# A change to a kernel

A Trainium2 kernel in Tile for eight cores. Each change is traced through the code before it is run; then its result is given, and at the end why.

## The inputs

From the reference program:

~~~python
D_MODEL = 1024
BATCH = 1
SEQ = 256
DEPTH = 2
N_MIXERS = 2
N_HEADS = 16
HEAD_DIM = D_MODEL // N_HEADS
MOBA_BLOCK = 256
MOBA_TOPK = 3
Q_CHUNK = 128
POOL_WINDOWS = (2, 4, 8, 16)
N_POOL_GROUPS = len(POOL_WINDOWS)
POOL_GROUP_DIM = D_MODEL // N_POOL_GROUPS
D_FF = ((8 * D_MODEL // 3 + 127) // 128) * 128
N_ATTN_LAYERS = (DEPTH + N_MIXERS - 1) // N_MIXERS
N_POOL_LAYERS = DEPTH // N_MIXERS
EPS = 1e-6
NEG = -1e30
kernel_name = "hybrid_moba_pool_macaron"
_drawn_inputs = setup_float32
def setup_float32(seed: int = 0) -> dict:
    key = jax.random.key(0)
    ks = jax.random.split(key, 11)
    f32 = jnp.float32
    x = jax.random.normal(ks[0], (BATCH, SEQ, D_MODEL), f32)
    ln_gains = 1.0 + 0.02 * jax.random.normal(ks[1], (DEPTH, 3, D_MODEL), f32)
    ffn_w_gate = jax.random.normal(ks[2], (DEPTH, 2, D_MODEL, D_FF), f32) * D_MODEL ** -0.5
    ffn_w_up = jax.random.normal(ks[3], (DEPTH, 2, D_MODEL, D_FF), f32) * D_MODEL ** -0.5
    ffn_w_down = jax.random.normal(ks[4], (DEPTH, 2, D_FF, D_MODEL), f32) * D_FF ** -0.5
    attn_w_qkv = jax.random.normal(ks[5], (N_ATTN_LAYERS, D_MODEL, 3 * D_MODEL), f32) * D_MODEL ** -0.5
    attn_w_o = jax.random.normal(ks[6], (N_ATTN_LAYERS, D_MODEL, D_MODEL), f32) * D_MODEL ** -0.5
    pool_w = jax.random.normal(ks[7], (N_POOL_LAYERS, N_POOL_GROUPS, POOL_GROUP_DIM, POOL_GROUP_DIM), f32) * POOL_GROUP_DIM ** -0.5
    pool_scale = 1.0 + 0.1 * jax.random.normal(ks[8], (N_POOL_LAYERS, D_MODEL), f32)
    final_gain = 1.0 + 0.02 * jax.random.normal(ks[9], (D_MODEL,), f32)
    return {"x": x, "ln_gains": ln_gains, "ffn_w_gate": ffn_w_gate, "ffn_w_up": ffn_w_up,
            "ffn_w_down": ffn_w_down, "attn_w_qkv": attn_w_qkv, "attn_w_o": attn_w_o,
            "pool_w": pool_w, "pool_scale": pool_scale, "final_gain": final_gain}
def setup_float32(seed=0):
    import zlib
    import numpy as np
    out = dict(_drawn_inputs(seed))
    spreads = {}
    factors = {}
    for name, (base, spread) in spreads.items():
        noise = np.random.default_rng([zlib.crc32(name.encode()), seed]).standard_normal(out[name].shape)
        drawn = base * np.exp(spread * noise) if base else spread * noise
        out[name] = __import__('jax').numpy.asarray(drawn.astype(out[name].dtype))
    for name, factor in factors.items():
        out[name] = (out[name] * factor).astype(out[name].dtype)
    return out
def setup_inputs():
    return {k: jnp.asarray(v).astype(jnp.bfloat16) for k, v in setup_float32(0).items()}
~~~

## The kernel

This version passes the check below.

~~~python
import numpy as np
from concourse import mybir
import concourse.bass as bass
AX = ("core_a", "core_b", "hbm")
D, S, DFF, F = 1024, 256, 2816, 352
EPS = 1e-6
BF = mybir.dt.bfloat16
FP = mybir.dt.float32
ACT = mybir.ActivationFunctionType
ALU = mybir.AluOpType
ENG = mybir.EngineType
def input_shard_spec():
    return {
        "ffn_w_gate": (None, None, None, AX),
        "ffn_w_up": (None, None, None, AX),
        "ffn_w_down": (None, None, AX, None),
        "attn_w_o": (None, None, AX),
        "pool_w": (None, ("core_a", "core_b"), None, "hbm"),
        "pool_scale": (None, AX),
        "final_gain": (AX,),
    }
def _dist_table():
    q = np.arange(128)[:, None]
    k = np.arange(256)[None, :]
    dist = 128 + q - k
    return np.where(dist >= 0, dist, 1e30).astype(np.float32)
def _slope_table():
    t = np.zeros((8, 128, 2), np.float32)
    for c in range(8):
        for i in range(2):
            t[c, :, i] = -8 * np.float32(2.0 ** (-8.0 * (2 * c + i + 1) / 16))
    return t
def _pool_table(np_bf):
    t = np.arange(128)[:, None]
    tp = np.arange(128)[None, :]
    out = np.zeros((8, 128, 3, 128), np.float32)
    for c in range(8):
        w = (2, 4, 8, 16)[c // 2]
        d = tp - t
        inwin = (d >= 0) & (d < w)
        out[c, :, 0, :] = np.where(inwin, 1.0 / np.minimum(tp + 1, w), 0.0) - (d == 0)
        out[c, :, 1, :] = np.where(inwin, 1.0 / w, 0.0) - (d == 0)
        d2 = d + 128
        out[c, :, 2, :] = np.where((d2 >= 0) & (d2 < w), 1.0 / w, 0.0)
    return out.astype(np_bf)
def kernel(tc, ins, outs):
    nc = tc.nc
    np_bf = mybir.dt.np(BF) if hasattr(mybir.dt, "np") else None
    if np_bf is None:
        import ml_dtypes
        np_bf = ml_dtypes.bfloat16
    ident_np = np.eye(128, dtype=np.float32)
    t_dist = nc.inline_tensor(_dist_table().astype(np_bf), name="dist_tab")
    t_slope = nc.inline_tensor(_slope_table(), name="slope_tab")
    t_pool = nc.inline_tensor(_pool_table(np_bf), name="pool_tab")
    t_idb = nc.inline_tensor(np.concatenate([ident_np, 0.5 * ident_np], 1).astype(np_bf), name="ident_tab")
    t_idf = nc.inline_tensor(ident_np, name="identf_tab")
    out = outs[0]
    with tc.sbuf_pool(name="sb", bufs=1) as sb, tc.psum_pool(name="ps", bufs=1) as ps:
        cnt = [0]
        ROT = dict(snd=3, s=1, pr=2, dgs=2, ptb=2, o=2, sq=2, xg=4, res=4, resg=4, dg=2, rb=4, gs=2, sl=2, s2=2, a=2,
                   ms=4, vb=2, rc=4, ot=2, sf=2, junk=2, lss=2, lq=1, ssrow=4, raw=2)
        def T(shape, dt, nm):
            cnt[0] += 1
            if nm in ROT:
                return sb.tile(shape, dt, name=f"{nm}_{cnt[0]}", tag=nm, bufs=ROT[nm])
            return sb.tile(shape, dt, name=f"{nm}_{cnt[0]}")
        def P(shape, tag, dt=FP, bufs=1):
            cnt[0] += 1
            return ps.tile(shape, dt, name=f"p{tag}_{cnt[0]}", tag=tag, bufs=bufs)
        idb = T([128, 256], BF, "idb")
        idf = T([128, 128], FP, "idf")
        ident, halfid = idb[:, 0:128], idb[:, 128:256]
        onesf = T([128, 128], FP, "onesf")
        onesb = T([128, 1], BF, "onesb")
        mhalf = T([128, 1], FP, "mhalf")
        ones8 = T([8, 128], BF, "ones8")
        ones1 = T([1, 128], BF, "ones1")
        xt = [T([128, 1024], BF, "xt") for _ in range(2)]
        x0 = [T([128, 8, 128], BF, "x0") for _ in range(2)]
        g0row = T([8, 128], BF, "g0row")
        g0 = T([128, 8], FP, "g0")
        sqj = T([128, 1024], BF, "sqj")
        grow = T([6, 128], BF, "grow")
        prow = T([1, 128], BF, "prow")
        wz = T([128, 512], BF, "wz")
        warm = T([128, 1], FP, "warm")
        gfrow = T([1, 128], BF, "gfrow")
        gcol = T([128, 8], FP, "gcol")
        psg = T([128, 1], FP, "psg")
        pscol = T([128, 1], FP, "pscol")
        gfb = T([128, 128], FP, "gfb")
        alibi = T([128, 2, 256], FP, "alibi")
        dist = T([128, 256], BF, "dist")
        slope = T([128, 2], FP, "slope")
        pmat = T([128, 3, 128], BF, "pmat")
        wg = [T([128, 8, F], BF, f"wg{f}") for f in range(4)]
        wu = [T([128, 8, F], BF, f"wu{f}") for f in range(4)]
        wd = [T([128, 3, 1024], BF, f"wd{f}") for f in range(4)]
        wqkv = T([128, 8, 3, 128], BF, "wqkv")
        wo = T([128, 8, 128], BF, "wo")
        wpool = T([128, 2, 128], BF, "wpool")
        RX = [x0] + [[T([128, 8, 128], BF, f"rx{n}") for _ in range(2)] for n in range(1, 6)]
        RS = [None] + [[T([8, 128], BF, f"rs{n}") for _ in range(2)] for n in range(1, 6)]
        RA = [[T([128, 8, 128], BF, f"ra{n}") for _ in range(2)] for n in range(3)]
        RO = [T([128, 8, 128], BF, "ro") for _ in range(2)]
        RL = [[T([128, 8, w], BF, "rl") for _ in range(128 // w)] for w in (128, 64)]
        RF = [[T([128, 8, w], BF, "rf") for _ in range(128 // w)] for w in (128, 64)]
        RQ = [T([128, 8 * (128 // w) + 1], FP, "rq") for w in (128, 64)]
        recvs = [t[:] for g in RX[1:] + RS[1:] + RA + RL + RF for t in g] + [t[:] for t in RO] + [t[:, 0:t.shape[1] - 1] for t in RQ]
        nc.vector.memset(wz[:], 0.0)
        nc.vector.memset(mhalf[:], -0.5)
        dma = nc.sync.dma_start
        dma(out=xt[0][:], in_=ins["x"][0, 0:128, :])
        nc.scalar.dma_start(out=idb[:], in_=t_idb[:, :])
        nc.scalar.dma_start(out=g0row[:], in_=ins["ln_gains"][0, 0].rearrange("(k p) -> k p", k=8))
        nc.scalar.activation(out=warm[:], in_=mhalf[:], func=ACT.Silu)
        def ffn_loads(f):
            l, i = f // 2, f % 2
            g = ins["ffn_w_gate"][l, i].rearrange("(k p) f -> p k f", p=128)
            u = ins["ffn_w_up"][l, i].rearrange("(k p) f -> p k f", p=128)
            r = []
            for w, src in ((wg[f], g), (wu[f], u)):
                for q in range(4):
                    r.append((w[:, 2 * q:2 * q + 2, 0:F], src[:, 2 * q:2 * q + 2, :]))
            for kt in range(3):
                n = 128 if kt < 2 else 96
                r.append((wd[f][0:n, kt, :], ins["ffn_w_down"][l, i, kt * 128:kt * 128 + n, :]))
            return r
        lq = ffn_loads(0)
        for d, src in lq[0:4]:
            dma(out=d, in_=src)
        dma(out=xt[1][:], in_=ins["x"][0, 128:256, :])
        for d, src in lq[4:]:
            dma(out=d, in_=src)
        pid = nc.sync.partition_id()
        dma(out=grow[:], in_=ins["ln_gains"][:, :, bass.ds(pid * 128, 128)].rearrange("l i f -> (l i) f"))
        dma(out=dist[:], in_=t_dist[:, :])
        dma(out=slope[:], in_=t_slope[bass.ds(pid, 1)].rearrange("o p a -> (o p) a"))
        wq_src = ins["attn_w_qkv"][0].rearrange("(k p) f -> p k f", p=128)
        lq = []
        for j in range(3):
            for q in range(2):
                lq.append((wqkv[:, 4 * q:4 * q + 4, j, :], wq_src[:, 4 * q:4 * q + 4, bass.ds(pid * 128 + j * 1024, 128)]))
        wo_src = ins["attn_w_o"][0].rearrange("(k p) f -> p k f", p=128)
        for q in range(2):
            lq.append((wo[:, 4 * q:4 * q + 4, :], wo_src[:, 4 * q:4 * q + 4, :]))
        lq += ffn_loads(1)
        lq.append((prow[:], ins["pool_scale"][:, :]))
        lq += ffn_loads(2)
        lq.append((wpool[:], ins["pool_w"][0, 0].rearrange("(k p) f -> p k f", p=128)))
        lq.append((pmat[:], t_pool[bass.ds(pid, 1)].rearrange("o p a b -> (o p) a b")))
        lq.append((gfrow[:], ins["final_gain"][:].unsqueeze(0)))
        lq += ffn_loads(3)
        sync_dep = mybir.DependencyInfo(mybir.DependencyClass.Sync, mybir.DependencyReason.DATA)
        last_mm = [None]
        for d, src in lq[:3]:
            dma(out=d, in_=src)
        lq = lq[3:]
        def pump(n=1):
            while n > 0 and lq:
                if lq:
                    d, src = lq.pop(0)
                    n -= 0 if d.shape[0] == 1 else 1
                    li = dma(out=d, in_=src)
                    if last_mm[0] is not None:
                        tc.add_manual_dep(li.ins, last_mm[0].ins.name, sync_dep, reason="paced load")
        nc.vector.memset(onesb[:], 1.0)
        for t in RQ:
            nc.gpsimd.memset(t[:, t.shape[1] - 1:t.shape[1]], EPS)
        nc.vector.memset(onesf[:], 1.0)
        nc.vector.memset(ones8[:], 1.0)
        nc.vector.memset(ones1[:], 1.0)
        nc.vector.tensor_copy(out=idf[:], in_=ident)
        groups = [list(range(8))]
        with tc.collective(replica_groups=groups, shared_outs=recvs, sems=40) as cc, \
                tc.manual_schedule(engines={ENG.PE, ENG.Activation, ENG.DVE, ENG.Pool}):
            pid_pe = nc.tensor.partition_id()
            own = nc.tensor.snap(pid_pe * 128)
            grp2 = nc.tensor.snap((pid_pe // 2) * 2)
            sem_i = [0]
            def bcast(dst, src, **kw):
                s = cc.sems[sem_i[0]]
                sem_i[0] += 1
                inc = cc.remote_dma_broadcast_einops(dst, src, remote_sem=s, **kw)
                cc.wait_inc(s, inc, acquire=[dst])
            res = [None, None]
            resg = [None, None]
            rcol = [None, None]
            rbc = [None, None]
            sqt = [None, None]
            def square(h):
                sq = T([128, 128], BF, "sq")
                nc.scalar.activation(out=sq[:], in_=res[h][:], func=ACT.Square, scale=1.0 / 32)
                sqt[h] = sq
            def publish(n, h, on_dve=False):
                p = P([1, 128], "m", bufs=2)
                last_mm[0] = nc.tensor.matmul(p[:], lhsT=onesb[:], rhs=sqt[h][:], start=True, stop=True)
                row = T([1, 128], BF, "ssrow")
                if on_dve:
                    nc.vector.tensor_copy(out=row[:], in_=p[:])
                else:
                    nc.scalar.activation(out=row[:], in_=p[:], func=ACT.Copy)
                bcast(RS[n][h][:], row[:], repeat="R p f -> S (R p) f")
            def new_x(n, h, p, col, addg):
                xg = T([128, 128], BF, "xg")
                nc.vector.scalar_tensor_tensor(out=xg[:], in0=p, scalar=col, in1=addg, op0=ALU.mult, op1=ALU.add)
                bcast(RX[n][h][:], xg[:], repeat="R p f -> S p R f")
            def prep_resg(n, h):
                rg = T([128, 128], FP, "resg")
                nc.scalar.activation(out=rg[:], in_=res[h][:], func=ACT.Copy, scale=gcol[:, n:n + 1])
                resg[h] = rg
            def start_ss(h):
                ss = T([128, 1], FP, "ms")
                nc.scalar.activation(out=sqj[:], in_=xt[h][:], func=ACT.Square, scale=1.0 / 32, accum_out=ss[:])
                return ss
            def start_t(h):
                ps = []
                for q, tag in enumerate(("d2", "s", "m", "m")):
                    p = P([128, 2, 128], tag, dt=BF, bufs=2 if tag == "m" else 1)
                    for k in range(2):
                        c = (q * 2 + k) * 128
                        nc.tensor.transpose(p[:, k, :], xt[h][:, c:c + 128], ident)
                    ps.append(p)
                return ps
            def start_e(h, q, p, on_act=False):
                if on_act:
                    for k in range(2):
                        nc.scalar.activation(out=x0[h][:, 2 * q + k, :], in_=p[:, k, :], func=ACT.Copy, scale=g0[:, 2 * q + k:2 * q + k + 1])
                else:
                    nc.vector.tensor_tensor(out=x0[h][:, 2 * q:2 * q + 2, :], in0=p[:], in1=g0[:, 2 * q:2 * q + 2].unsqueeze(2).to_broadcast([128, 2, 128]), op=ALU.mult)
            def start_res(h):
                p = P([128, 128], "m", dt=BF, bufs=2)
                nc.tensor.transpose(p[:], xt[h][:, bass.ds(own, 128)], ident)
                r = T([128, 128], FP, "res")
                nc.vector.tensor_copy(out=r[:], in_=p[:])
                res[h] = r
            def to_rstd(h, src):
                v = T([128, 1], FP, "ms")
                nc.vector.tensor_scalar(out=v[:], in0=src, scalar1=EPS, scalar2=None, op0=ALU.add)
                rc = T([128, 1], FP, "rc")
                nc.gpsimd.tensor_tensor(out=rc[:], in0=v[:], in1=mhalf[:], op=ALU.pow)
                rcol[h] = rc
            def rstd(n, h):
                p = P([128, 1], "m", bufs=2)
                nc.tensor.matmul(p[:], lhsT=RS[n][h][:], rhs=onesb[0:8, :], start=True, stop=True)
                to_rstd(h, p[:])
            def ffn_gu(f, n, h, first=False, pumps=(3, 0), pre=None, within={}, preh={}, on_dve=(1,), late=False):
                x = RX[n][h]
                G = P([128, F], "g")
                sl = T([128, F], BF, "sl")
                at_ = T([128, F], BF, "gs")
                a = T([128, 3, 128], BF, "a")
                def mm(dst, w, ks, lo, hi):
                    for k in ks:
                        last_mm[0] = nc.tensor.matmul(dst, lhsT=x[:, k, :], rhs=w[:, k, lo:hi], start=k == 0, stop=k == 7)
                def gate():
                    nc.scalar.activation(out=sl[:], in_=G[:], func=ACT.Silu, scale=rcol[h][:])
                def hidden(m, src):
                    lo, hi = m * 128, min(F, m * 128 + 128)
                    nc.vector.scalar_tensor_tensor(out=at_[:, lo:hi], in0=src[:, 0:hi - lo], scalar=rcol[h][:], in1=sl[:, lo:hi], op0=ALU.mult, op1=ALU.mult)
                def turn(m):
                    lo, hi = m * 128, min(F, m * 128 + 128)
                    p = P([128, 128], ("m", "d2", "m")[m], dt=BF, bufs=(2, 1, 2)[m])
                    nc.tensor.transpose(p[0:hi - lo, :], at_[:, lo:hi], ident)
                    if m in on_dve:
                        nc.vector.tensor_copy(out=a[0:hi - lo, m, :], in_=p[0:hi - lo, :])
                    else:
                        nc.scalar.activation(out=a[0:hi - lo, m, :], in_=p[0:hi - lo, :], func=ACT.Copy)
                todo = [lambda: turn(0), lambda: turn(1), lambda: turn(2)]
                if first:
                    mm(G[:], wg[f], range(8), 0, F)
                    gate()
                    ts = start_t(1)
                    for q in range(4):
                        start_e(1, q, ts[q], on_act=q > 1)
                    U = [P([128, 128], t) for t in ("u", "d1", "d0")]
                    for k in range(8):
                        for m in range(3):
                            hi = min(F, m * 128 + 128)
                            mm(U[m][:, 0:hi - m * 128], wu[f], (k,), m * 128, hi)
                    for m in range(3):
                        hidden(m, U[m])
                    yield a, todo
                    return
                for k in range(8):
                    mm(G[:], wg[f], (k,), 0, F)
                    if k in within:
                        within[k]()
                    if k == 3:
                        pump(pumps[0])
                        yield
                if pre:
                    pre()
                gate()
                yield
                for m, tag in enumerate("u d1 g".split()):
                    U = P([128, 128], tag)
                    lo, hi = m * 128, min(F, m * 128 + 128)
                    mm(U[:, 0:hi - lo], wu[f], range(8), lo, hi)
                    if m == 2:
                        pump(pumps[1])
                    if m in preh:
                        preh[m]()
                    hidden(m, U)
                    yield
                    if m == 2 or m and not late:
                        todo.pop(0)()
                yield a, todo
            def ffn_down(f, h, at, mid=None, mid0=None, midk=None, mid1=None):
                a, todo = at
                snd = T([128, 8, 128], BF, "snd")
                while len(todo) > 1:
                    todo.pop(0)()
                ds = {0: P([128, 4, 128], "d0"), 4: P([128, 4, 128], "d1")}
                def mm(d, lo, j, kt):
                    n = 128 if kt < 2 else 96
                    last_mm[0] = nc.tensor.matmul(d[:, j - lo, :], lhsT=wd[f][0:n, kt, j * 128:(j + 1) * 128], rhs=a[0:n, kt, :],
                                                  start=kt == 0 and j == lo, stop=kt == 2, skip_group_check=True)
                for kt in range(3):
                    if kt == 1:
                        while todo:
                            todo.pop(0)()
                        if midk:
                            midk()
                    if kt == 2 and mid1:
                        mid1()
                    for lo, hi in ((0, 4), (4, 6)):
                        for j in range(lo, hi):
                            mm(ds[lo], lo, j, kt)
                        if kt == 2:
                            if lo == 4:
                                nc.vector.tensor_copy(out=snd[:, 4:6, :], in_=ds[4][:, 0:2, :])
                                if mid:
                                    mid()
                            else:
                                nc.scalar.activation(out=snd[:, 0:4, :], in_=ds[0][:], func=ACT.Copy)
                                if mid0:
                                    mid0()
                ds[6] = P([128, 4, 128], "d2")
                for j in range(6, 8):
                    for kt in range(3):
                        mm(ds[6], 6, j, kt)
                nc.scalar.activation(out=snd[:, 6:8, :], in_=ds[6][:, 0:2, :], func=ACT.Copy)
                bcast(RA[f][h][:], snd[:], rearrange="R P S F -> S P R F")
            def ffn_sum(f, n, h, later=False):
                p = P([128, 128], "s")
                for r in range(8):
                    nc.tensor.matmul(p[:], lhsT=halfid, rhs=RA[f][h][:, r, :], start=r == 0, stop=r == 7)
                new_x(n, h, p[:], gcol[:, n:n + 1], resg[h][:])
                if later:
                    return p
                add_res(h, p)
            def add_res(h, p):
                r2 = T([128, 128], FP, "res")
                nc.vector.tensor_tensor(out=r2[:], in0=p[:], in1=res[h][:], op=ALU.add)
                res[h] = r2
            kT = T([128, 256], BF, "kT")
            vv = [T([128, 128], BF, "v") for _ in range(2)]
            qT = [T([128, 128], BF, "qT") for _ in range(2)]
            def attn_qkv(n, h, within, spread_at):
                x = RX[n][h]
                pq, pk, pv = P([128, 128], "g"), P([128, 128], "d2"), P([128, 128], "u")
                raw = T([128, 2, 128], FP, "raw")
                pr = []
                def spread():
                    pr.append(P([128, 128], "m", bufs=2))
                    nc.tensor.matmul(pr[0][:], lhsT=rcol[h][:].to_broadcast([128, 128]), rhs=idf[:], start=True, stop=True)
                for j, p in enumerate((pq, pk, pv)):
                    for k in range(8):
                        w, xs = wqkv[:, k, j, :], x[:, k, :]
                        last_mm[0] = nc.tensor.matmul(p[:], lhsT=w if j < 2 else xs, rhs=xs if j < 2 else w, start=k == 0, stop=k == 7)
                        if (j, k) in within:
                            within[j, k]()
                        if (j, k) == spread_at:
                            spread()
                    if j < 2:
                        nc.vector.tensor_copy(out=raw[:, j, :], in_=p[:])
                    if j in within:
                        within[j]()
                pr = pr[0]
                nc.vector.tensor_tensor(out=qT[h][:], in0=raw[:, 0, :], in1=pr[:], op=ALU.mult)
                nc.vector.tensor_tensor(out=kT[:, h * 128:(h + 1) * 128], in0=raw[:, 1, :], in1=pr[:], op=ALU.mult)
                nc.scalar.activation(out=vv[h][:], in_=pv[:], func=ACT.Copy, scale=rcol[h][:])
            at = [{}, {}]
            def attn_scores(h, between=None):
                nk = 128 * (h + 1)
                s = T([128, 2, 256], FP, "s")
                nmx = T([128, 2], FP, "nmx")
                sm = T([128, 2], FP, "sm")
                rr = T([128, 2], FP, "rr")
                pr = T([128, 2, 256], BF, "pr")
                pss = []
                for i in range(2):
                    p = P([128, 256], "d%d" % i)
                    last_mm[0] = nc.tensor.matmul(p[:, 0:nk], lhsT=qT[h][64 * i:64 * i + 64, :], rhs=kT[64 * i:64 * i + 64, 0:nk], start=True, stop=True)
                    pss.append(p)
                for i in range(2):
                    nc.vector.tensor_tensor_reduce(out=s[:, i, 0:nk], in0=pss[i][:, 0:nk], in1=alibi[:, i, 256 - nk:256], scale=-0.125, scalar=3.0e38, op0=ALU.add, op1=ALU.min, accum_out=nmx[:, i:i + 1])
                    if between and not i:
                        between()
                    nc.scalar.activation(out=pr[:, i, 0:nk], in_=s[:, i, 0:nk], func=ACT.Exp, bias=nmx[:, i:i + 1], scale=-1.0, accum_out=sm[:, i:i + 1])
                    if between and not i:
                        square(0)
                at[h].update(pr=pr, sm=sm, rr=rr)
            def attn_norm(h):
                rr = at[h]["rr"]
                p = P([128, 128], "m", bufs=2)
                for i in range(2):
                    nc.tensor.matmul(p[64 * i:64 * i + 64, :], lhsT=rr[:, i:i + 1].to_broadcast([128, 64]), rhs=idf[:], start=True, stop=True)
                rb = T([128, 128], FP, "rb")
                if h:
                    nc.vector.tensor_copy(out=rb[:], in_=p[:])
                else:
                    nc.scalar.activation(out=rb[:], in_=p[:], func=ACT.Copy)
                at[h]["rb"] = rb
            def attn_pt(h, heads=(0, 1)):
                pr, sm, rr = at[h]["pr"], at[h]["sm"], at[h]["rr"]
                if "ptb" not in at[h]:
                    at[h]["ptb"] = T([128, 4, 128], BF, "ptb")
                ptb = at[h]["ptb"]
                for i in heads:
                    if i:
                        nc.vector.reciprocal(out=rr[:], in_=sm[:])
                    pt = P([128, 2, 128], (("d2", "u") if h else ("d0", "d1"))[i], dt=BF)
                    for b in range(h + 1):
                        last_mm[0] = nc.tensor.transpose(pt[:, b, :], pr[:, i, b * 128:(b + 1) * 128], ident)
                    nc.vector.tensor_copy(out=ptb[:, 2 * i:2 * i + h + 1, :], in_=pt[:, 0:h + 1, :])
            def attn_pv(h):
                ptb, rb = at[h]["ptb"], at[h]["rb"]
                po = P([128, 128], "s")
                for i in range(2):
                    for b in range(h + 1):
                        last_mm[0] = nc.tensor.matmul(po[64 * i:64 * i + 64, :], lhsT=vv[b][:, 64 * i:64 * i + 64], rhs=ptb[:, 2 * i + b, :], start=b == 0, stop=b == h)
                ot = T([128, 128], BF, "ot")
                nc.vector.tensor_tensor(out=ot[:], in0=po[:], in1=rb[:], op=ALU.mult)
                bcast(RO[h][:], ot[:], repeat="R p f -> S p R f")
            def attn_out(n, h, sq=True, later=False):
                p = P([128, 128], "s")
                for k in range(8):
                    nc.tensor.matmul(p[:], lhsT=wo[:, k, :], rhs=RO[h][:, k, :], start=k == 0, stop=k == 7)
                new_x(n, h, p[:], gcol[:, n:n + 1], resg[h][:])
                if later:
                    return p
                add_res(h, p)
                if sq:
                    square(h)
            zz = [T([128, 128], BF, "z") for _ in range(2)]
            def pool_z(n, h):
                p = P([128, 128], "s")
                for k in range(2):
                    last_mm[0] = nc.tensor.matmul(p[:], lhsT=RX[n][h][:, bass.ds(grp2 + k, 1), :].rearrange("p o f -> p (o f)"), rhs=wpool[:, k, :], start=k == 0, stop=k == 1)
                return p
            def pool_scale(h, p):
                nc.vector.tensor_scalar(out=zz[h][:], in0=p[:], scalar1=rcol[h][:], scalar2=None, op0=ALU.mult)
            def pool_mix(n, h, tag):
                p = P([128, 128], tag)
                last_mm[0] = nc.tensor.matmul(p[:], lhsT=zz[h][:], rhs=pmat[:, h, :], start=True, stop=h == 0)
                if h:
                    nc.tensor.matmul(p[:], lhsT=zz[0][:], rhs=pmat[:, 2, :], start=False, stop=True)
                new_x(n + 1, h, p[:], psg[:], resg[h][:])
                r2 = T([128, 128], FP, "res")
                nc.vector.scalar_tensor_tensor(out=r2[:], in0=p[:], scalar=pscol[:], in1=res[h][:], op0=ALU.mult, op1=ALU.add)
                res[h] = r2
                if not h:
                    square(h)
            def last_down(f, h, at, midk=None, mid1=None, early=None):
                a, todo = at
                while len(todo) > (0 if h else 1):
                    todo.pop(0)()
                if h and midk:
                    midk()
                C = len(RF[h])
                w = 128 // C
                for c in range(C):
                    snd = T([128, 8, w], BF, "snd")
                    nb = 512 // w
                    last = c == C - 1
                    blocks = [(0, 4, "d0"), (4, 6, "d1"), (6, 8, "d2")] if C == 1 else [(0, 8, "d0")] if not last else [(0, 4, "d1"), (4, 8, "d2")]
                    if c and early:
                        early()
                    for lo, hi, tag in blocks:
                        d = P([128, nb, w], tag)
                        for kt in range(3):
                            n = 128 if kt < 2 else 96
                            rhs = wd[f][0:n, kt, :].rearrange("p (j c) -> p j c", j=8)[:, lo:hi, c * w:(c + 1) * w]
                            nc.tensor.matmul(d[:, 0:hi - lo, :], lhsT=a[0:n, kt, :], rhs=rhs, start=kt == 0, stop=kt == 2)
                            if todo and kt == 0:
                                todo.pop(0)()
                                if midk:
                                    midk()
                        if lo == 0 and c == 0 and mid1:
                            mid1()
                        if tag == "d1":
                            nc.vector.tensor_copy(out=snd[:, lo:hi, :], in_=d[:, 0:hi - lo, :])
                        else:
                            nc.scalar.activation(out=snd[:, lo:hi, :], in_=d[:, 0:hi - lo, :], func=ACT.Copy)
                    bcast(RL[h][c][:], snd[:], rearrange="R P S F -> S P R F")
            def last_res(h, c):
                w = 128 // len(RF[h])
                p = P([128, w], "s" if c == 0 else "g")
                nc.tensor.matmul(p[:], lhsT=res[h][:], rhs=idf[:, c * w:(c + 1) * w], start=True, stop=False)
                return p
            def last_sum(h, c, p):
                for r in range(8):
                    nc.tensor.matmul(p[:], lhsT=halfid, rhs=RL[h][c][:, r, :], start=False, stop=r == 7)
            def last_send(h, c, p):
                w = 128 // len(RF[h])
                sf = T([128, w], BF, "sf")
                ss = T([128, 1], FP, "lss")
                junk = T([128, w], BF, "junk")
                nc.scalar.activation(out=junk[:], in_=p[:], func=ACT.Square, scale=1.0 / 32, accum_out=ss[:])
                bcast(RQ[h][:, 8 * c:8 * c + 8].rearrange("p (r o) -> p r o", o=1), ss[:], repeat="R p f -> S p R f")
                li = nc.vector.tensor_tensor(out=sf[:], in0=p[:], in1=gfb[:, c * w:(c + 1) * w], op=ALU.mult)
                bcast(RF[h][c][:], sf[:], repeat="R p f -> S p R f")
                return li
            def last_rstd(h):
                v = T([128, 1], FP, "ms")
                nc.vector.tensor_reduce(out=v[:], in_=RQ[h][:], axis=mybir.AxisListType.X, op=ALU.add)
                rc = T([128, 1], FP, "rc")
                nc.vector.reciprocal(out=v[:], in_=v[:])
                nc.scalar.activation(out=rc[:], in_=v[:], func=ACT.Sqrt)
                rcol[h] = rc
            def last_norm(h):
                o = T([128, 8, 128], BF, "o")
                rc = rcol[h]
                if len(RF[h]) == 1:
                    nc.vector.tensor_scalar(out=o[:], in0=RF[h][0][:], scalar1=rc[:], scalar2=None, op0=ALU.mult)
                else:
                    nc.vector.tensor_scalar(out=o[:, :, 0:64], in0=RF[h][0][:], scalar1=rc[:], scalar2=None, op0=ALU.mult)
                    nc.scalar.activation(out=o[:, 3:8, 64:128], in_=RF[h][1][:, 3:8], func=ACT.Copy, scale=rc[:])
                    nc.vector.tensor_scalar(out=o[:, 0:3, 64:128], in0=RF[h][1][:, 0:3], scalar1=rc[:], scalar2=None, op0=ALU.mult)
                return o
            def last_out(h, o, after=None):
                li = dma(out=out[0, h * 128:(h + 1) * 128, :], in_=o[:].rearrange("p a b -> p (a b)"))
                if after is not None:
                    tc.add_manual_dep(li.ins, after.ins.name, sync_dep, reason="paced store")
            pw = P([128, 512], "u")
            for _ in range(5):
                nc.tensor.matmul(pw[:], lhsT=wz[:, 0:128], rhs=wz[:], start=True, stop=True)
            pt = P([128, 8], "m", dt=BF, bufs=2)
            nc.tensor.transpose(pt[:], g0row[:], ident[0:8, 0:8])
            nc.vector.tensor_copy(out=g0[:], in_=pt[:])
            ss0 = start_ss(0)
            to_rstd(0, ss0[:])
            for q, p in enumerate(start_t(0)):
                start_e(0, q, p)
            def gu(f, n, h, at=None, **kw):
                for i, a in enumerate(ffn_gu(f, n, h, **kw)):
                    if at and i in at:
                        at[i]()
                return a
            def gains():
                pt = P([128, 8], "m", dt=BF, bufs=2)
                nc.tensor.transpose(pt[:, 0:6], grow[:], ident[0:6, 0:6])
                nc.vector.tensor_copy(out=gcol[:, 0:6], in_=pt[:, 0:6])
                prep_resg(1, 0)
            def keep_warm(k, tag):
                p = P([128, 512], tag)
                for _ in range(k):
                    last_mm[0] = nc.tensor.matmul(p[:], lhsT=wz[:, 0:128], rhs=wz[:], start=True, stop=True)
            def warm_act(func):
                nc.scalar.activation(out=warm[:], in_=onesf[:, 0:1], func=func)
            a0 = gu(0, 0, 0, first=True)
            ss1 = start_ss(1)
            to_rstd(1, ss1[:])
            for i in range(2):
                nc.gpsimd.tensor_scalar(out=alibi[:, i, :], in0=dist[:], scalar1=slope[:, i:i + 1], scalar2=None, op0=ALU.mult)
            todo0 = a0[1]
            g1 = ffn_gu(0, 0, 1, pumps=(1, 0), within={
                4: lambda: todo0.pop(0)(), 5: lambda: todo0.pop(0)(),
                6: lambda: (todo0.pop(0)(), ffn_down(0, 0, a0, mid0=lambda: start_res(0), mid=lambda: start_res(1)))})
            for i, a in enumerate(g1):
                if i == 1:
                    gains()
                elif i == 2:
                    pump(2)
                elif i == 5:
                    ffn_sum(0, 1, 0)
            ffn_down(0, 1, a, midk=lambda: (square(0), prep_resg(1, 1)), mid1=lambda: publish(1, 0))
            warm_act(ACT.Exp)
            prep_resg(2, 0)
            attn_qkv(1, 0, {(0, 5): lambda: (pump(3), rstd(1, 0))}, (2, 4))
            pb = ffn_sum(0, 1, 1, later=True)
            attn_scores(0)
            add_res(1, pb)
            pump(1)
            square(1)
            keep_warm(2, "d2")
            attn_pt(0, (0,))
            pump(1)
            keep_warm(1, "d2")
            attn_pt(0, (1,))
            publish(1, 1)
            attn_norm(0)
            attn_pv(0)
            prep_resg(2, 1)
            attn_qkv(1, 1, {0: lambda: (pump(4), rstd(1, 1))}, (2, 7))
            po = attn_out(2, 0, later=True)
            attn_scores(1, lambda: add_res(0, po))
            keep_warm(3, "u")
            publish(2, 0, on_dve=True)
            pump(3)
            warm_act(ACT.Silu)
            attn_pt(1, (0,))
            a = gu(1, 2, 0, {1: lambda: pump(3), 2: lambda: prep_resg(3, 0), 5: lambda: attn_out(2, 1, sq=False)}, pumps=(0, 0),
                   within={0: lambda: attn_pt(1, (1,)), 2: lambda: attn_norm(1), 3: lambda: (rstd(2, 0), attn_pv(1))}, late=True, on_dve=(0,))
            ffn_down(1, 0, a, midk=lambda: (pump(2), square(1)), mid0=lambda: publish(2, 1))
            prep_resg(3, 1)
            a = gu(1, 2, 1, {2: lambda: ffn_sum(1, 3, 0), 3: lambda: pump(1), 4: lambda: (square(0), prep_resg(4, 0))}, pumps=(3, 0), within={4: lambda: rstd(2, 1)})
            ffn_down(1, 1, a, midk=lambda: (pump(2), publish(3, 0)))
            rstd(3, 0)
            a = gu(2, 3, 0, {2: lambda: ffn_sum(1, 3, 1), 3: lambda: pump(1), 4: lambda: (square(1), prep_resg(4, 1))})
            ffn_down(2, 0, a, midk=lambda: (pump(2), publish(3, 1)))
            rstd(3, 1)
            def pscale():
                pt = P([128, 2], "m", dt=BF, bufs=2)
                nc.tensor.transpose(pt[:, 0:1], prow[:], ident[0:1, 0:1])
                nc.vector.tensor_copy(out=pscol[:], in_=pt[:, 0:1])
                pg = P([128, 128], "m", bufs=2)
                nc.tensor.matmul(pg[:], lhsT=ones1[:], rhs=gfrow[:], start=True, stop=True)
                nc.scalar.activation(out=gfb[:], in_=pg[:], func=ACT.Copy)
                nc.vector.tensor_tensor(out=psg[:], in0=pscol[:], in1=gcol[:, 5:6], op=ALU.mult)
            a = gu(2, 3, 1, {0: pscale, 2: lambda: ffn_sum(2, 4, 0), 3: lambda: pump(1), 4: lambda: (square(0), prep_resg(5, 0)), 5: lambda: publish(4, 0)})
            zb = []
            ffn_down(2, 1, a, midk=lambda: pump(2), mid1=lambda: zb.append(pool_z(4, 0)), mid0=lambda: rstd(4, 0))
            z = zb.pop()
            pool_scale(0, z)
            pool_mix(4, 0, "g")
            keep_warm(2, "u")
            pump(1)
            keep_warm(2, "u")
            publish(5, 0)
            ffn_sum(2, 4, 1)
            square(1)
            prep_resg(5, 1)
            keep_warm(1, "u")
            pump(1)
            a = gu(3, 5, 0, {0: lambda: publish(4, 1), 2: lambda: zb.append(pool_z(4, 1)), 3: lambda: pool_scale(1, zb[0]), 5: lambda: pool_mix(4, 1, "s")},
                   pumps=(1, 0), within={2: lambda: rstd(5, 0)}, preh={0: lambda: rstd(4, 1)})
            assert not lq, len(lq)
            last_down(3, 0, a, midk=lambda: square(1), mid1=lambda: publish(5, 1))
            p0 = last_res(0, 0)
            a = gu(3, 5, 1, {0: lambda: rstd(5, 1), 2: lambda: warm_act(ACT.Sqrt), 5: lambda: last_sum(0, 0, p0)}, on_dve=(0, 1))
            last_down(3, 1, a, midk=lambda: last_send(0, 0, p0))
            last_rstd(0)
            o0 = last_norm(0)
            ps = [last_res(1, c) for c in range(2)]
            for c in range(2):
                last_sum(1, c, ps[c])
                sent = last_send(1, c, ps[c])
            last_out(0, o0, after=sent)
            last_rstd(1)
            last_out(1, last_norm(1))
~~~

## The check

Each version is built for the chip and then run in the instruction-level simulator with its race detector on. The run must end, and the outputs must be finite and agree with the reference within bounds. A version can fail by a data race, a semaphore race, a deadlock, NaN or inf, wrong values, a read of memory that it has not written, or a refusal by the build. The simulator fills memory that was never written with NaN and refuses most reads of bytes that still belong to an earlier tile. Tile gives a tile its slot at its first write; tiles of one tag take their slots in the order in which the code first writes them, while other ready work may be reordered; a deadlock over slots is found when the kernel is built.

## Change 1, to the kernel above

~~~diff
--- before.py
+++ after.py
@@ -236,10 +236,8 @@
                 nc.vector.tensor_copy(out=r[:], in_=p[:])
                 res[h] = r
             def to_rstd(h, src):
-                v = T([128, 1], FP, "ms")
-                nc.vector.tensor_scalar(out=v[:], in0=src, scalar1=EPS, scalar2=None, op0=ALU.add)
                 rc = T([128, 1], FP, "rc")
-                nc.gpsimd.tensor_tensor(out=rc[:], in0=v[:], in1=mhalf[:], op=ALU.pow)
+                nc.gpsimd.tensor_scalar(out=rc[:], in0=src, scalar1=EPS, scalar2=-0.5, op0=ALU.add, op1=ALU.pow)
                 rcol[h] = rc
             def rstd(n, h):
                 p = P([128, 1], "m", bufs=2)
~~~

### Trace

1. The diff has one hunk, in `to_rstd(h, src)`. It removes the tile `v` (tag "ms", [128, 1] fp32) and the VectorE `tensor_scalar` that wrote `src + EPS` into it. It replaces the GpSimd `tensor_tensor` with `op=ALU.pow` on `v` and `mhalf` by a GpSimd `tensor_scalar` with `in0=src`, `scalar1=EPS`, `scalar2=-0.5`, `op0=ALU.add`, `op1=ALU.pow`. Tags touched: "ms" loses one allocation per call, "rc" is unchanged. `src` is now read by GpSimd directly.

2. Callers of `to_rstd`. Two direct ones are `to_rstd(0, ss0[:])` and `to_rstd(1, ss1[:])`. There `ss` comes from `start_ss`, `ss = T([128, 1], FP, "ms")`, an SBUF tile from `sb`, written by `accum_out=ss[:]` of the Square activation. The third is in `rstd(n, h)`: `p = P([128, 1], "m", bufs=2)`, then `nc.tensor.matmul(p[:], lhsT=RS[n][h][:], rhs=onesb[0:8, :], ...)`, then `to_rstd(h, p[:])`. `P` allocates with `ps.tile`, and `ps` is `tc.psum_pool(name="ps", bufs=1)`.

3. Is `P` perhaps rebound to an SBUF pool? `start_t` has a local list named `ps`, and the late line `ps = [last_res(1, c) for c in range(2)]` rebinds `ps` in `kernel`. `P` closes over `ps` of `kernel`. That rebinding runs after every `rstd` call, and all `P` calls inside its comprehension run before the assignment. So at each `rstd` call `ps` is the PSUM pool, and `p[:]` is a PSUM address.

4. Values for the SBUF callers: old, `v = ss + 1e-6`, then `v ** -0.5` through `mhalf`. New, `(ss + 1e-6) ** -0.5` with op0 before op1. Input is mean square, since `scale=1.0 / 32` squared gives 1/1024. The arithmetic is the same, and the output `rc` is fp32 [128, 1]. With x drawn from a normal distribution the base is near 1, hence positive. These two calls remain legal: GpSimd reads and writes SBUF only, and `nc.gpsimd.tensor_scalar` is already used for `alibi`.

5. Slots: "ms" has 4 buffers. Fewer first writes under that tag only relaxes its rotation. The remaining users are `start_ss` and `last_rstd`, so no cycle over slots arises. "rc" with 4 buffers keeps its order. `mhalf` is still written by the VectorE memset and read by the `warm` Silu, so nothing is orphaned.

6. The first PSUM call traced: `attn_qkv(1, 0, {(0, 5): lambda: (pump(3), rstd(1, 0))}, (2, 4))`. At j=0, k=5 it calls `rstd(1, 0)`: the matmul of K=8, M=128, N=1 fills `p` in a "m" bank. Then the changed line gives GpSimd `in0=p[:]` in PSUM and `out=rc[:]` in SBUF. Before, VectorE did the PSUM read, and GpSimd saw only `v` and `mhalf`, both SBUF. A middle call is `rstd(3, 0)` and the last is `rstd(5, 1)`; each has the same form.

7. Can any engine choice rescue that operand? The instruction is written as `nc.gpsimd.tensor_scalar`, not an engine-agnostic op, so nothing moves it to VectorE. The Trainium skill's PSUM page says GpSimd has neither PSUM read nor write ports, and that a GpSimd op with a PSUM operand fails the compiler back end's verifier with "GPSIMD Instructions cannot access PSUM". The operand is the streamed tensor input, and the memory rule covers it whatever its size.

8. Would something else be met earlier? The calls before `rstd(1, 0)` build only SBUF forms of the changed line. Ordering of `rc` against its readers, such as `scale=rcol[h][:]`, is still a tracked tile dependency. No remote semaphore is touched, because `bcast` and `sem_i` are unchanged. The removed VectorE instruction carried no manual dependency.

9. Weighing: the two SBUF calls close by step 4, and the slot question closes by step 5. Every `rstd` call gives GpSimd a PSUM input, which is certain on every schedule and is decided from the instruction's operands before any run. The forecast is a refusal by the build, first met at the GpSimd instruction from `rstd(1, 0)`.

Verdict before the run: the build refuses it (chance of passing: 2 in 100).

### Result

The version was refused by the build.

~~~text
AssertionError: tensor_scalar on nc.gpsimd: op0=add and op1=pow must each be one of bypass, add, subtract, mult, max, min, is_equal, is_gt, is_ge, is_le, is_lt, the Pool engine's TENSOR_SCALAR op set (neuron-cc: NCC_IXCG966 "Instruction engine check failed (Pool)"; a bit-vector op pair is a Vector-engine-only form there, NCC_IBIR766). not_equal and the bit-vector ops run on nc.vector.tensor_scalar; divide, pow, mod and abs_max on neither engine's tensor_scalar
~~~

## Why change 1 failed

Another version passed the same check. Against the failing version (the hunks that bear on the fault; 8 others are left out):

~~~diff
--- before.py
+++ after.py
@@ -236,9 +238,21 @@
                 nc.vector.tensor_copy(out=r[:], in_=p[:])
                 res[h] = r
             def to_rstd(h, src):
+                v = T([128, 1], FP, "ms")
+                nc.vector.tensor_scalar(out=v[:], in0=src, scalar1=EPS, scalar2=None, op0=ALU.add)
                 rc = T([128, 1], FP, "rc")
-                nc.gpsimd.tensor_scalar(out=rc[:], in0=src, scalar1=EPS, scalar2=-0.5, op0=ALU.add, op1=ALU.pow)
+                nc.gpsimd.tensor_tensor(out=rc[:], in0=v[:], in1=mhalf[:], op=ALU.pow)
                 rcol[h] = rc
+            def rstd_act(n, h):
+                p = P([128, 1], "m", bufs=2)
+                nc.tensor.matmul(p[:], lhsT=RS[n][h][:], rhs=onesb[0:8, :], start=True, stop=True)
+                v = T([128, 1], FP, "ms")
+                nc.scalar.activation(out=v[:], in_=p[:], func=ACT.Ln, bias=epscol[:])
+                rc = T([128, 1], FP, "rc")
+                nc.scalar.activation(out=rc[:], in_=v[:], func=ACT.Exp, scale=-0.5)
+                rcol[h] = rc
+            def ln_exp():
+                nc.scalar.preload_act_table_set("natural_log_exp_and_others")
             def rstd(n, h):
                 p = P([128, 1], "m", bufs=2)
                 nc.tensor.matmul(p[:], lhsT=RS[n][h][:], rhs=onesb[0:8, :], start=True, stop=True)
~~~

The build stops on the changed line `nc.gpsimd.tensor_scalar(out=rc[:], in0=src, scalar1=EPS, scalar2=-0.5, op0=ALU.add, op1=ALU.pow)`. The assertion requires both `op0` and `op1` to be in the Pool engine's TENSOR_SCALAR set. `add` is in it; `pow` is not, and the message says neither `nc.gpsimd` nor `nc.vector` takes `pow` in `tensor_scalar`. That rule comes from the message alone. The operator pair is fixed in `to_rstd`, so any call meets it. The message names no call; the first in program order is likely `to_rstd(0, ss0[:])`, whose source is an SBUF tile.

The passing kernel computes the power as `nc.gpsimd.tensor_tensor(out=rc[:], in0=v[:], in1=mhalf[:], op=ALU.pow)`, a different instruction form that its build accepts, after VectorE has added `EPS`. The printed hunk restores both lines, which is a cure.

A second illegality stood behind it: `rstd` passes `p[:]`, a PSUM tile, as `src` to GpSimd. The Trainium skill's PSUM page says GpSimd cannot access PSUM and the back end's verifier rejects it. The restored VectorE read of `src` removes that too. The message does not mention PSUM.

On a chip. The build refuses this version, so no program exists and nothing reaches a chip.

The trace in hindsight. The refusal was foreseen, but by a different cause: the trace rests on the PSUM operand, while the assertion is about `op1=pow`. No step asks whether `pow` is legal in a GpSimd `tensor_scalar`. Step 4 is false at "These two calls remain legal": both carry the refused pair, and the `alibi` call it cites uses only `ALU.mult`. Step 8 is false in treating the calls before `rstd(1, 0)` as harmless, and step 9 at "the two SBUF calls close by step 4" and at "first met at the GpSimd instruction from `rstd(1, 0)`"; `to_rstd(0, ss0[:])` comes earlier in the program. Steps 6 and 7 describe a real second fault by the PSUM page, absent from the passing version, but this build's message does not report it.

To carry over. When two instructions are fused into one GpSimd `tensor_scalar`, check each of `op0` and `op1` against that instruction's own operator set, since acceptance of `pow` in `tensor_tensor` does not carry over. Check also whether the moved read now takes a PSUM operand.
